# A change to a kernel

A Trainium2 kernel in raw Bass. Each change is traced through the code before it is run; then its result is given, and at the end why.

## The inputs

From the reference program:

~~~python
D_MODEL = 1024
BATCH = 1
SEQ = 512
DEPTH = 1
DEC_BATCH = 8
DEC_SEQ = 1
PAST_LEN = 4096
PAGE_SIZE = 128
N_META = 16
D_MIX = 2 * D_MODEL
SSD_WIDTH = D_MODEL // 1
SSD_HEAD_DIM = 64
SSD_HEADS = SSD_WIDTH // SSD_HEAD_DIM
SSD_GROUPS = 2
SSD_HPG = SSD_HEADS // SSD_GROUPS
SSD_STATE = 128
SSD_CONV = 4
SSD_CHUNK = 128
SSD_CONV_DIM = SSD_WIDTH + 2 * SSD_GROUPS * SSD_STATE
S5_WIDTH = D_MIX - SSD_WIDTH
S5_GROUP_CH = 16
S5_GROUPS = S5_WIDTH // S5_GROUP_CH
S5_STATE = 64
IN_COLS = SSD_WIDTH + SSD_CONV_DIM + SSD_HEADS + S5_WIDTH
MOE_GROUPS = 4
MOE_EPG = 8
MOE_EXPERTS = MOE_GROUPS * MOE_EPG
MOE_TOP_K = 2
MOE_D_FF = 512
EPS = 1e-6
kernel_name = 'hymba_ssd_s5_hiermoe_step'
~~~

The reference program's inputs, by name, type and shape:

~~~text
x_prompt: float32 [1, 512, 1024]
x_sample: float32 [8, 1, 1024]
state_ssd_conv: float32 [1, 8, 3, 1536]
state_ssd_ssm: float32 [1, 8, 16, 64, 128]
state_s5_re: float32 [1, 8, 64, 64]
state_s5_im: float32 [1, 8, 64, 64]
meta_tokens: float32 [16, 1024]
norm_mix: float32 [1, 1024]
w_in: float32 [1, 1024, 3600]
conv_w: float32 [1, 4, 1536]
conv_b: float32 [1, 1536]
dt_bias: float32 [1, 16]
a_log: float32 [1, 16]
d_ssd: float32 [1, 16]
ssd_norm: float32 [1, 1024]
s5_a_re: float32 [1, 64, 64]
s5_a_im: float32 [1, 64, 64]
s5_log_dt: float32 [1, 64]
s5_b_re: float32 [1, 64, 64, 16]
s5_b_im: float32 [1, 64, 64, 16]
s5_c_re: float32 [1, 64, 16, 64]
s5_c_im: float32 [1, 64, 16, 64]
s5_d: float32 [1, 64, 16]
w_glu: float32 [1, 1024, 1024]
b_glu: float32 [1, 1024]
s5_norm: float32 [1, 1024]
w_out: float32 [1, 2048, 1024]
norm_ffn: float32 [1, 1024]
router_coarse_w: float32 [1, 1024, 4]
router_coarse_b: float32 [1, 4]
router_fine_w: float32 [1, 4, 1024, 8]
router_fine_b: float32 [1, 4, 8]
w_gate: float32 [1, 32, 1024, 512]
w_up: float32 [1, 32, 1024, 512]
w_down: float32 [1, 32, 512, 1024]
norm_final: float32 [1024]
~~~

## The kernel

This version passes the check below. Parts that the changes do not touch are left out, as marked.

~~~python
from contextlib import ExitStack
import numpy as np
import concourse.bass as bass
from concourse import mybir
F32 = mybir.dt.float32
BF16 = mybir.dt.bfloat16
I32 = mybir.dt.int32
ACT = mybir.ActivationFunctionType
ALU = mybir.AluOpType
AX = mybir.AxisListType
P = 128
D = 1024
KD = D // P
SEQ = 512
META = 16
NP_ = META + SEQ
NS = 8
N = NP_ + NS
SPLIT = 264
HALVES = ((0, SPLIT), (SPLIT, N))
TT = [(i * P, min(P, N - i * P)) for i in range(5)]
CH = [(i * P, min(P, NP_ - i * P)) for i in range(5)]
EPS = 1e-6
HEADS, HD, NSTATE, CONV = 16, 64, 128, 4
XBC = 12
G5, C5, S5 = 64, 16, 64
J = 8
# ... lines 28 to 30 left out
UC = COL_S7 + NS
WIN = 96
YC = COL_S7
E, EPG, EG, FF = 32, 8, 4, 512
T = 64
MAXT = E + (2 * N) // (T + 1)
IDXC = 56
RING = 4
WBUF = 3
E_LOOP = E // WBUF
PF_GMIX, PF_CW, PF_CB, PF_D, PF_GSSD, PF_GS5, PF_BGLU, PF_ALOG, PF_N = 0, 8, 56, 68, 76, 84, 92, 100, 108
C_ID, C_TRI, C_SGN, C_M0, C_M1, C_VAL, C_TOK, C_IO, C_N = 0, 128, 256, 257, 258, 259, 264, 269, 333
MAGIC = 12582912.0
TWO_PI_HI, TWO_PI_MID = 6.28125, 0.0019340515136718750
TWO_PI_LO = 2 * np.pi - TWO_PI_HI - TWO_PI_MID
PI_F = 3.1415925
def build(nc, a):
    ctx = ExitStack()
    with ctx:
        def sb(name, shape, dt=F32):
            return ctx.enter_context(nc.sbuf_tensor("sb_" + name, shape, dt))
        def sem(name):
            return ctx.enter_context(nc.semaphore(name))
        def scratch(name, shape, dt=F32):
            return nc.dram_tensor(name, shape, dt, kind="Internal").ap()
        u_scr = scratch("u_scr", [D, N])
        q_scr = scratch("q_scr", [J, G5 * 2 * S5])
        y_scr = scratch("y_scr", [D, N])
        x2_scr = scratch("x2_scr", [N, D])
        ye_scr = scratch("ye_scr", [(MAXT + RING) * T, D])
        arena = sb("arena", [P, 47408])
        def part(off, *shape, p=(0, P)):
            n = int(np.prod(shape))
            v = arena[p[0]:p[1], off:off + n]
            if len(shape) == 1:
                return v
            names = "abcd"[:len(shape)]
            return v.rearrange(f"p ({' '.join(names)}) -> p {' '.join(names)}",
                               **{k: s for k, s in zip(names, shape)})
# ... lines 70 to 79 left out
        U = part(14944, 5328)
# ... lines 81 to 90 left out
        QB = part(39216, 32, 2, S5)
        BT = part(43312, 32, 2, S5)
# ... lines 93 to 95 left out
        def tv(i):
            return part(tmp + G5 * i, G5)
# ... lines 98 to 106 left out
        ySSD = xcX
# ... lines 108 to 110 left out
        bcb = [part(25984 + 512 * i, 4, NSTATE) for i in range(NS)]
        yraw = part(14944, 8, N)
        yg = part(0, KD, N)
        sig = part(30832, KD, N)
        sq = part(39920, KD, N)
        wo = [part(14944, KD, 512), part(4288, KD, 512)]
        W_off = [35120, 22640, 10352]
        Wg = [part(o, KD, FF) for o in W_off]
        Wu = [part(o + 4096, KD, FF) for o in W_off]
        Wd = [part(o + 8192, 4, D) for o in W_off]
        xg = [part(4288 + 1024 * i, D, p=(0, T)) for i in range(RING)]
        oh_row, oh_tile = part(4288, 10, T), part(4928, 10, IDXC)
        xst = part(8384, D, p=(0, T))
# ... lines 124 to 132 left out
        rt = [21232]
        def small(*shape):
            rt[0] += int(np.prod(shape))
            return part(rt[0] - int(np.prod(shape)), *shape)
# ... lines 137 to 143 left out
        G = [part(10352 + 1024 * i, D) for i in range(10)]
        gfin = part(20592, D)
        cst = sb("cst", [P, C_N])
        pf = sb("pf", [P, PF_N])
# ... lines 148 to 153 left out
        rmsN = kxf[:, D:D + N]
# ... lines 155 to 181 left out
        ps = ctx.enter_context(nc.psum_tensor("ps", [P, 8, 512], F32))
        ident = cst[:, C_ID:C_ID + P]
        tri = cst[:, C_TRI:C_TRI + P]
        def bc(ap, axis, n):
            v = ap.unsqueeze(axis)
            return v.broadcast_to([*v.shape[:axis], n, *v.shape[axis + 1:]])
# ... lines 188 to 192 left out
        ones_set, sq_done, ms_done, root_in, root_out = (sem(x) for x in (
            "ones_set", "sq_done", "ms_done", "root_in", "root_out"))
        xn_done = sem("xn_done")
        dve, pool, act = sem("dve_order"), sem("pool_order"), sem("act_order")
        s5_act, s5_dve = sem("s5_act"), sem("s5_dve")
        pow_done, wt_done, wp_done, bb_done, q_done = (sem(x) for x in (
            "pow_done", "wt_done", "wp_done", "bb_done", "q_done"))
        k_mm, k_ev, qt_mm, qt_ev, q_st = (sem(x) for x in ("k_mm", "k_ev", "qt_mm", "qt_ev", "q_st"))
        u_st = [sem(f"u_st{i}") for i in range(2)]
        u_ld, u_zero, h_zero, t_zero, t_ld, h0_ld = (sem(x) for x in (
            "u_ld", "u_zero", "h_zero", "t_zero", "t_ld", "h0_ld"))
        qb_ld = [sem(f"qb_ld{i}") for i in range(2)]
        v_done, v_mm, v_ev = sem("v_done"), sem("v_mm"), sem("v_ev")
        lc_mm, lc_ev = sem("lc_mm"), sem("lc_ev")
        raw_done, conv_done, silu_done = sem("raw_done"), sem("conv_done"), sem("silu_done")
        h_done, y5_mm, y5_ev, y5_st = sem("h_done"), sem("y5_mm"), sem("y5_ev"), sem("y5_st")
        outs = sem("outs")
        s5_out = sem("s5_out")
        dt_mm, dt_ev, dtt_mm, dt_done = sem("dt_mm"), sem("dt_ev"), sem("dtt_mm"), sem("dt_done")
        sa_mm, sa_evd, sa_eva, de_in, de_out = (sem(x) for x in ("sa_mm", "sa_evd", "sa_eva", "de_in", "de_out"))
        cb_mm, l_in, l_exp, e2_done, m_done, cs_done = (sem(x) for x in (
            "cb_mm", "l_in", "l_exp", "e2_done", "m_done", "cs_done"))
        y_mm, y_ev, st_mm, st_ev, z_done, ssm_out = (sem(x) for x in (
            "y_mm", "y_ev", "st_mm", "st_ev", "z_done", "ssm_out"))
        ds_mm, ds_ev, ea_out, bcs_mm, bcs_ev = (sem(x) for x in ("ds_mm", "ds_ev", "ea_out", "bcs_mm", "bcs_ev"))
        h0s_ld = [sem(f"h0s_ld{i}") for i in range(2)]
        h0s_st = [sem(f"h0s_st{i}") for i in range(2)]
        hn_done = sem("hn_done")
        zs_done, gt_done, ys_done = sem("zs_done"), sem("gt_done"), sem("ys_done")
        yraw_ld, smv_done = sem("yraw_ld"), sem("smv_done")
        gelu_done, y2_done = sem("gelu_done"), sem("y2_done")
        wo_ld = [sem(f"wo_ld{i}") for i in range(2)]
        x1_ld, o_mm, o_ev = sem("x1_ld"), sem("o_mm"), sem("o_ev")
        gfin_ld = sem("gfin_ld")
        moe_ld, xs_sq, x2_done, x2_st, x2t_mm, x2t_ev, lg_mm, lg_ev, lgt_mm, lg_done = (
            sem(x) for x in ("moe_ld", "xs_sq", "x2_done", "x2_st", "x2t_mm",
                             "x2t_ev", "lg_mm", "lg_ev", "lgt_mm", "lg_done"))
        r_in, r_out, ob_done, rank_mm, slot_done, oh_done, tab_mm, tab_ev = (sem(x) for x in (
            "r_in", "r_out", "ob_done", "rank_mm", "slot_done", "oh_done", "tab_mm", "tab_ev"))
        wg_ld = [sem(f"wg_ld{i}") for i in range(WBUF)]
        wu_ld = [sem(f"wu_ld{i}") for i in range(WBUF)]
        wd_ld = [sem(f"wd_ld{i}") for i in range(WBUF)]
        gath = [sem(f"gath{i}") for i in range(RING)]
# ... lines 236 to 240 left out
        gsrc = a["w_gate"].rearrange("e (p k) n -> e p k n", k=KD)
        usrc = a["w_up"].rearrange("e (p k) n -> e p k n", k=KD)
        dsrc = a["w_down"].rearrange("e (k p) n -> e p k n", k=4)
        def conv_tile(i):
            return 8 + i if i < 4 else i - 4
        def conv_dst(i):
            return xcB[:, i, :] if i < 4 else xcX[:, i - 4, :]
        NW = 36
        def tile_bound(eng, i, least):
            return eng.value_load(cum[0:1, i], min_val=least, max_val=MAXT)
        block = ctx.enter_context(nc.Block())
        @block.sync
        def _(sp):
            sp.dma_start(cst[:], a["consts"]).then_inc(ld_const, 16)
            sp.dma_start(pf[:], a["pf"]).then_inc(ld_const, 16)
            for i in range(2):
                sp.dma_start(xT[:, 4 * i:4 * i + 4, :],
# ... lines 258 to 270 left out
            def ring_load(w):
                sp.wait_ge(wide_done, w - 2)
                src = a["wi"][w] if w < 28 else a["wglu"][w - 28]
                sp.dma_start(ring[w % 3], src.rearrange("p (k n) -> p k n", k=KD)).then_inc(ring_full[w % 3], 16)
# ... lines 275 to 299 left out
            def qb_loads(half):
                for j in range(J):
                    sp.dma_start(QB[16 * j:16 * j + 16],
                                 q_scr[j, 4096 * half:4096 * half + 4096].partition_broadcast(16)
                                 .rearrange("q (g r s) -> q g r s", g=32, r=2)).then_inc(qb_ld[half], 16)
                    sp.dma_start(BT[16 * j:16 * j + 16],
                                 a["s5bt"][:, 4096 * half:4096 * half + 4096]
                                 .rearrange("q (g r s) -> q g r s", g=32, r=2)).then_inc(qb_ld[half], 16)
# ... lines 308 to 316 left out
            def toeplitz(r):
                for j in range(J):
                    sp.dma_start(Tm[16 * j:16 * j + 16, r::4, j:J, :],
                                 Kx[32 * r:32 * r + 16, :, 0:J - j, :]).then_inc(t_ld, 16)
# ... lines 321 to 345 left out
            wsrc = a["w_out"].rearrange("(k p) n -> p k n", p=P)
            def wo_load(q):
                sp.dma_start(wo[q % 2], wsrc[:, 8 * (q // 2):8 * (q // 2) + 8,
                                             512 * (q % 2):512 * (q % 2) + 512]).then_inc(wo_ld[q % 2], 16)
            sp.wait_ge(gelu_done, 8)
            wo_load(0)
            sp.wait_ge(st_ev, 5)
            sp.dma_start(a["o_ssm_p"], Hs.rearrange("p h d -> p (h d)")).then_inc(ssm_out, 16)
            for w in range(31, NW):
                ring_load(w)
            sp.wait_ge(y2_done, 8)
            sp.wait_ge(ssm_out, 16)
            for i, (t0, n) in enumerate(TT):
                sp.dma_start(x1[i][0:n], a["xtok"][t0:t0 + n, :]).then_inc(x1_ld, 16)
            sp.wait_ge(wide_done, NW)
            wo_load(1)
            sp.wait_ge(gt_done, 1)
            sp.dma_start(gffn, a["gffn"].partition_broadcast(P)).then_inc(moe_ld, 16)
            sp.dma_start(wr, a["wr"].rearrange("p (k n) -> p k n", k=KD)).then_inc(moe_ld, 16)
            for s in range(2):
                sp.wait_ge(h0s_st[s], 64)
            sp.dma_start(Wg[1], gsrc[1]).then_inc(wg_ld[1], 16)
            sp.dma_start(Wu[1], usrc[1]).then_inc(wu_ld[1], 16)
            sp.wait_ge(o_mm, 5)
            wo_load(2)
            sp.wait_ge(ms_done, 3)
            sp.dma_start(Wg[0], gsrc[0]).then_inc(wg_ld[0], 16)
            sp.dma_start(Wu[0], usrc[0]).then_inc(wu_ld[0], 16)
            sp.dma_start(Wd[0], dsrc[0]).then_inc(wd_ld[0], 16)
            sp.wait_ge(o_mm, 10)
            wo_load(3)
            sp.dma_start(Wg[2], gsrc[2]).then_inc(wg_ld[2], 16)
            sp.wait_ge(o_mm, 15)
            sp.dma_start(Wu[2], usrc[2]).then_inc(wu_ld[2], 16)
            sp.wait_ge(o_mm, 20)
            sp.wait_ge(x2_st, 80)
            sp.dma_start(Wd[1], dsrc[1]).then_inc(wd_ld[1], 16)
            sp.wait_ge(tab_ev, 1)
            sp.wait_ge(gath[RING - 1], 16)
            sp.dma_start(Wd[2], dsrc[2]).then_inc(wd_ld[2], 16)
            def load_expert(s, gate_src, up_src, down_src, before):
                done = tile_bound(sp, before, 1)
                sp.wait_ge(umm, done)
                sp.dma_start(Wg[s], gate_src).then_inc(wg_ld[s], 16)
                sp.dma_start(Wu[s], up_src).then_inc(wu_ld[s], 16)
                sp.wait_ge(dmm, done + 1)
                sp.dma_start(Wd[s], down_src).then_inc(wd_ld[s], 16)
# ... lines 393 to 395 left out
                    load_expert(s, *(w[bass.ds(e, 1)].rearrange("a p k n -> (a p) k n") for w in (gsrc, usrc, dsrc)),
                                bass.ds(e - (WBUF - 1), 1))
            for e in range(E_LOOP * WBUF, E):
                load_expert(e % WBUF, gsrc[e], usrc[e], dsrc[e], slice(e - WBUF + 1, e - WBUF + 2))
            done = tile_bound(sp, slice(E_LOOP * WBUF, E_LOOP * WBUF + 1), 1)
            sp.wait_ge(dmm, done + 1)
            sp.dma_start(gfin, a["gfin"].partition_broadcast(P)).then_inc(gfin_ld, 16)
        @block.gpsimd
        def _(pl):
            cnt = [0]
            def link(ins):
                cnt[0] += 1
                ins.then_inc(pool, 1)
                pl.wait_ge(pool, cnt[0])
            nc.gpsimd.memset(U, 0.0).then_inc(u_zero, 1)
            pl.wait_ge(ld_stk, 16)
            pl.wait_ge(pow_done, 1)
            nc.gpsimd.tensor_tensor(Wt, bc(stk[:, 1], 2, J + 1), bc(Pim.rearrange("p t g -> p g t"), 3, C5),
                                    ALU.mult).then_inc(wt_done, 1)
            pl.wait_ge(wp_done, 1)
            HA = part(HA_off, 76, G5)
            nc.gpsimd.memset(HA[:, 75], 0.0)
            nc.gpsimd.memset(HA[:, 0], 0.0).then_inc(h_zero, 1)
            pl.dma_start(HA[:, COL_S0:COL_S0 + NS].rearrange("p b g -> p (b g)"),
                         a["h0s5"].rearrange("r s b -> (r s) b")).then_inc(h0_ld, 16)
            pl.wait_ge(v_done, 2)
            nc.gpsimd.memset(Tm, 0.0).then_inc(t_zero, 1)
            lo, hi = slice(0, 64), slice(64, 128)
            pl.wait_ge(h0_ld, 16)
            pl.wait_ge(v_ev, 16)
            pl.wait_ge(h_zero, 1)
            for c in range(NC5):
                here, nxt = HA[:, c], HA[:, c + 1]
                link(nc.gpsimd.tensor_tensor(rec[:, 0], Aj[:, 0, 0], here, ALU.mult))
                link(nc.gpsimd.tensor_tensor(rec[lo, 1], Aj[hi, 0, 1], here[hi], ALU.mult))
                link(nc.gpsimd.tensor_tensor(rec[hi, 1], Aj[lo, 0, 1], here[lo], ALU.mult))
                link(nc.gpsimd.tensor_tensor(nxt, nxt, rec[:, 0], ALU.add))
# ... lines 433 to 437 left out
            link(nc.gpsimd.tensor_tensor(smp[hi], bc(Aj[lo, 1, 1], 1, NS), h0v[lo], ALU.mult))
            nc.gpsimd.tensor_tensor(sst[:], sst[:], smp, ALU.add).then_inc(h_done, 1)
            pl.wait_ge(h_done, 1)
            pl.dma_start(a["o_s5p"].rearrange("r s g -> (r s) g"), HA[:, NC5]).then_inc(s5_out, 16)
            pl.dma_start(a["o_s5s"].rearrange("r s g -> (r s) g"), sst[:].rearrange("p b g -> p (b g)")).then_inc(s5_out, 16)
            pl.wait_ge(ea_out, 1)
# ... lines 444 to 448 left out
            for b in range(NS):
# ... lines 450 to 454 left out
                link(nc.gpsimd.tensor_tensor(smt, h0b[s], bc(eA[:, :, b], 2, NSTATE), ALU.mult))
                nc.gpsimd.tensor_tensor(h0b[s], smt, smu, ALU.add).then_inc(hn_done, 1)
                pl.wait_ge(hn_done, b + 1)
                pl.dma_start(hout[b], h0b[s]).then_inc(h0s_st[s], 16)
                if 1 <= b < NS - 1:
                    pl.wait_ge(h0s_st[1 - s], 16 * ((b - 1) // 2 + 1))
                    pl.wait_ge(smv_done, b)
                    pl.dma_start(h0b[1 - s], hin[b + 1]).then_inc(h0s_ld[1 - s], 16)
            pl.wait_ge(tab_ev, 1)
            pl.wait_ge(x2_st, 80)
            for u in range(RING):
                link(nc.gpsimd.tensor_copy(idc[u], idx[:, u:u + 1]))
                nc.gpsimd.indirect_dma_start(xg[u], None, x2_scr,
                                             bass.IndirectOffsetOnAxis(ap=idc[u], axis=0)).then_inc(gath[u], 16)
            nt = tile_bound(pl, slice(E, E + 1), E)
            with pl.Fori(0, (nt + RING - 1) // RING) as it:
                for u in range(RING):
                    pl.wait_ge(staged, it * RING + u + 1)
                    pl.nop(nofuse=True)
                    nc.gpsimd.tensor_copy(idc[u], idx[:, bass.ds(it * RING + u + RING, 1)]).then_inc(idc_done, 1)
                    pl.wait_ge(idc_done, it * RING + u + 1)
                    pl.nop(nofuse=True)
# ... lines 477 to 489 left out
        def _(pe):
            mm = nc.tensor.matmul
            def wide(w):
                src = xn if w < 28 else yg
                pe.wait_ge(ring_full[w % 3], 16 * (w // 3 + 1))
                if w >= 2:
                    pe.wait_ge(wide_free[w % 2], w // 2)
                if w == 28:
                    pe.wait_ge(gelu_done, 8)
                b0 = 2 * (w % 2)
                for k in range(KD):
                    if w == 0:
                        pe.wait_ge(xn_done, k + 1)
                    for h, (t0, t1) in enumerate(HALVES):
                        last = mm(ps[:, b0 + h, 0:t1 - t0], ring[w % 3][:, k, :], src[:, k, t0:t1],
                                  start=k == 0, stop=k == KD - 1)
                last.then_inc(wide_done, 1)
            def mean_square(src, done, each):
                for k in range(KD):
                    if each is not None:
                        pe.wait_ge(each, k + 1)
                    for h, (t0, t1) in enumerate(HALVES):
                        last = mm(ps[:, 4 + h, 0:t1 - t0], ones[:], src[:, k, t0:t1], start=k == 0, stop=k == KD - 1)
                last.then_inc(done, 1)
# ... lines 514 to 537 left out
            def state_inputs(rd):
                if rd % 8 == 0:
                    pe.wait_ge(v_done, rd // 8 + 1)
                if rd >= 2:
                    pe.wait_ge(v_ev, rd - 1)
                for q in range(4):
                    g = 4 * rd + q
                    last = mm(ps[:, 4 + rd % 2, q * WIN:q * WIN + WIN], Vm[:, g % 32], U[:, g * UC:g * UC + WIN],
                              start=True, stop=True)
                last.then_inc(v_mm, 1)
# ... lines 548 to 585 left out
            def state_outputs():
                pe.wait_ge(h_done, 1)
                pe.wait_ge(y_ev, 2)
                HAv = arena[:, HA_off:HA_off + WIN * G5].rearrange("p (c g) -> p g c", g=G5)
                for rd in range(16):
                    if rd >= 2:
                        pe.wait_ge(y5_ev, rd - 1)
                    for q in range(4):
                        g = 4 * rd + q
                        last = mm(ps[:, 4 + rd % 2, q * WIN:q * WIN + WIN], Wp[:, g, 1:J + 1, :], HAv[:, g, :],
                                  start=True, stop=True)
                    last.then_inc(y5_mm, 1)
            def sample_bc():
                pe.wait_ge(st_ev, 2)
                for i in range(4):
                    last = nc.tensor.transpose(ps[0:24, 7, i * P:(i + 1) * P], xcB[:, i, 4 * P:N], ident)
                last.then_inc(bcs_mm, 1)
                pe.wait_ge(y5_ev, 16)
                for b in range(NS):
                    pe.wait_ge(bcs_ev, max(1, b - 2))
                    mm(ps[:, 4 + b % 4, :], cst[0:24, C_ID + 16 + b:C_ID + 17 + b].broadcast_to([24, P]), bts[0:24],
                       start=True, stop=True).then_inc(bcs_mm, 1)
                pe.wait_ge(bcs_ev, 9)
# ... lines 609 to 623 left out
            def ssd_b(c):
                n = CH[c][1]
                pe.wait_ge(sa_evd, c + 1)
                pe.wait_ge(sa_eva, c + 1)
                for h in range(HEADS):
                    last = mm(ps[:, 4 + h // 4, (h % 4) * P:(h % 4) * P + n],
                              dav[0:n, c, h:h + 1].broadcast_to([n, P]), tri[0:n, 0:n], start=True, stop=True)
                last.then_inc(cb_mm, 1)
            def ssd_c(c):
# ... lines 633 to 636 left out
                for i in range(8):
# ... lines 638 to 641 left out
                    for r in range(2) if c else ():
                        h = 2 * i + r
                        last = mm(ps[64 * r:64 * r + 64, 4 + i // 4, (i % 4) * P:(i % 4) * P + n],
                                  Hs[:, h, :], E2[:, h, 0:n], start=False, stop=True)
                last.then_inc(y_mm, 1)
                for g in range(2):
                    last = mm(ps[:, 6 + g, :], btok[0:n, g, :], xde[0:n, 8 * g:8 * g + 8, :], start=True, stop=True)
                last.then_inc(st_mm, 1)
            pe.wait_ge(silu_done, XBC)
            for c in range(5):
# ... lines 652 to 662 left out
                wide(w)
            pe.wait_ge(sq_done, 16)
            mean_square(sq, ms_done, None)
            for w in range(32, 36):
                wide(w)
            def project_tile(q, i):
                src = ySSD if q < 2 else sig
                if i == 0:
                    pe.wait_ge(wo_ld[q % 2], 16 * (q // 2 + 1))
                t0, n = TT[i]
                o = 5 * q + i
                if o >= 4:
                    pe.wait_ge(o_ev, o - 3)
                for k in range(KD):
                    last = mm(ps[0:n, o % 4, :], src[:, k, t0:t0 + n], wo[q % 2][:, k, :], start=k == 0, stop=k == KD - 1)
                last.then_inc(o_mm, 1)
            def project(q):
                for i in range(5):
                    project_tile(q, i)
            pe.wait_ge(wide_free[0], 18)
            pe.wait_ge(wide_free[1], 18)
            pe.wait_ge(ys_done, 1)
            project(0)
            pe.wait_ge(sq_done, 24)
            mean_square(sq, ms_done, None)
            project(1)
            pe.wait_ge(ys_done, 2)
            project(2)
            def x2_transposes(i):
                n = TT[i][1]
                pe.wait_ge(x2_done, i + 1)
                if i:
                    pe.wait_ge(x2t_ev, i)
                for k in range(KD):
                    last = nc.tensor.transpose(ps[:, 4 + k // 4, (k % 4) * P:(k % 4) * P + n], x2[0:n, k * P:(k + 1) * P],
                                               cst[0:n, C_ID:C_ID + n])
                last.then_inc(x2t_mm, 1)
            def logits(i):
                n = TT[i][1]
                if i == 0:
                    pe.wait_ge(moe_ld, 32)
                else:
                    pe.wait_ge(lg_ev, i)
                pe.wait_ge(x2t_ev, i + 1)
                for k in range(KD):
                    last = mm(ps[0:36, 6, 0:n], wr[:, k, :], x2T[:, k, 0:n], start=k == 0, stop=k == KD - 1)
                last.then_inc(lg_mm, 1)
            def logits_back(i):
                n = TT[i][1]
                pe.wait_ge(lg_ev, i + 1)
                nc.tensor.transpose(ps[0:n, 7, i * 36:(i + 1) * 36], lgs[:, 0:n], cst[0:36, C_ID:C_ID + 36]).then_inc(lgt_mm, 1)
# ... lines 714 to 732 left out
            def x_transposes(q):
                pe.wait_ge(staged, q + 1)
                pe.nop(nofuse=True)
                for k in range(KD):
                    last = nc.tensor.transpose(ps[:, 2, k * T:(k + 1) * T], xst[:, k::KD], cst[0:T, C_ID:C_ID + T])
                last.then_inc(xtr, 1)
# ... lines 739 to 786 left out
        def _(ac):
            act_ = nc.scalar.activation
            cnt = [0]
            def link(ins):
                cnt[0] += 1
                ins.then_inc(act, 1)
                ac.wait_ge(act, cnt[0])
# ... lines 794 to 806 left out
            def evac_u(w):
                ac.wait_ge(wide_done, w + 1)
                if w >= 2:
                    ac.wait_ge(u_st[w % 2], 16 * (w // 2))
                b0 = 2 * (w % 2)
                dst = uD[w % 2]
                dj = dst[:, 0:NP_].rearrange("p (j m) -> p j m", j=J)
                act_(dj[:, :, 0:33], ps[:, b0, 0:SPLIT].rearrange("p (m j) -> p j m", j=J), ACT.Copy)
                act_(dj[:, :, 33:66], ps[:, b0 + 1, 0:SPLIT].rearrange("p (m j) -> p j m", j=J), ACT.Copy)
                act_(dst[:, NP_:N], ps[:, b0 + 1, SPLIT:N - SPLIT], ACT.Copy).then_inc(wide_free[w % 2], 1)
                ac.wait_ge(wide_free[w % 2], w // 2 + 1)
                ac.dma_start(u_scr[w * P:(w + 1) * P, :], dst).then_inc(u_st[w % 2], 16)
# ... lines 819 to 837 left out
            def conv_silu(i):
                ac.wait_ge(conv_done, i + 1)
                dst = conv_dst(i)
                act_(dst, dst, ACT.Silu).then_inc(silu_done, 1)
# ... lines 842 to 847 left out
            def states_evac(rd):
                ac.wait_ge(v_mm, rd + 1)
                src = ps[:, 4 + rd % 2, 0:4 * WIN].rearrange("p (q c) -> p q c", q=4)
                act_(part(HA_off, 76, G5)[:, 1:67, 4 * rd:4 * rd + 4].rearrange("p c g -> p g c"), src[:, :, 0:NC5], ACT.Copy)
                act_(sst[:, :, 4 * rd:4 * rd + 4].rearrange("p c g -> p g c"), src[:, :, COL_S7:COL_S7 + NS],
                     ACT.Copy).then_inc(v_ev, 1)
# ... lines 854 to 875 left out
            def z_evac(w):
                ac.wait_ge(wide_done, w + 1)
                b0 = 2 * (w % 2)
                act_(zT[:, w - 20, 0:SPLIT], ps[:, b0, 0:SPLIT], ACT.Copy)
                act_(zT[:, w - 20, SPLIT:N], ps[:, b0 + 1, 0:N - SPLIT], ACT.Copy).then_inc(wide_free[w % 2], 1)
            for c in range(5):
# ... lines 882 to 897 left out
                if c == 1:
                    ac.wait_ge(bcs_mm, 1)
                    ac.wait_ge(s5_out, 32)
                    act_(bts[0:24], ps[0:24, 7, :].rearrange("p (a q) -> p a q", a=4), ACT.Copy).then_inc(bcs_ev, 1)
                    for b in range(NS):
                        ac.wait_ge(bcs_mm, b + 2)
                        act_(bcb[b], ps[:, 4 + b % 4, :].rearrange("p (a q) -> p a q", a=4), ACT.Copy).then_inc(bcs_ev, 1)
                if c == 3:
                    ac.wait_ge(yraw_ld, 16)
# ... lines 907 to 911 left out
            ac.wait_ge(gt_done, 1)
            for k in range(KD):
                act_(sq[:, k, :], ySSD[:, k, :], ACT.Square).then_inc(sq_done, 1)
            def norm_root(i):
                ac.wait_ge(root_in, i + 2)
                act_(rmsN, rmsN, ACT.Sqrt).then_inc(root_out, 1)
            for w in range(28, 36):
                ac.wait_ge(wide_done, w + 1)
                b0 = 2 * (w % 2)
                i = w - 28
                act_(sig[:, i, 0:SPLIT], ps[:, b0, 0:SPLIT], ACT.Sigmoid, bias=pf[:, PF_BGLU + i:PF_BGLU + i + 1])
                act_(sig[:, i, SPLIT:N], ps[:, b0 + 1, 0:N - SPLIT], ACT.Sigmoid,
                     bias=pf[:, PF_BGLU + i:PF_BGLU + i + 1]).then_inc(wide_free[w % 2], 1)
                if w == 31:
                    norm_root(0)
            ac.wait_ge(ys_done, 1)
            for k in range(KD):
                ac.wait_ge(y2_done, k + 1)
                act_(sq[:, k, :], sig[:, k, :], ACT.Square).then_inc(sq_done, 1)
            norm_root(1)
            def moe_norm(i):
                n = TT[i][1]
                ac.wait_ge(o_ev, 15 + i + 1)
                if i:
                    ac.wait_ge(xs_sq, i)
                act_(junk[0:n], x1[i][0:n], ACT.Square, accum_out=ssum[0:n, i:i + 1]).then_inc(xs_sq, 1)
                ac.wait_ge(root_in, 4 + i)
                act_(ssum[:, i:i + 1], ssum[:, i:i + 1], ACT.Sqrt).then_inc(root_out, 1)
            def x2_store(i):
                t0, n = TT[i]
                ac.wait_ge(x2_done, i + 1)
                ac.dma_start(x2_scr[t0:t0 + n, :], x2[0:n, :]).then_inc(x2_st, 16)
            def x2_evac(i):
                n = TT[i][1]
                ac.wait_ge(x2t_mm, i + 1)
                if i:
                    ac.wait_ge(lg_mm, i)
                for h in range(2):
                    last = act_(x2T[:, 4 * h:4 * h + 4, 0:n],
                                ps[:, 4 + h, :].rearrange("p (k t) -> p k t", k=4)[:, :, 0:n], ACT.Copy)
                last.then_inc(x2t_ev, 1)
            def logits_evac(i):
                n = TT[i][1]
                ac.wait_ge(lg_mm, i + 1)
                if i:
                    ac.wait_ge(lgt_mm, i)
                act_(lgs[:, 0:n], ps[0:36, 6, 0:n], ACT.Identity, bias=brc[:]).then_inc(lg_ev, 1)
            for i in range(7):
                if i < 5:
# ... lines 961 to 1010 left out
        def _(dv):
            V = nc.vector
            cnt = [0]
            def link(ins):
                cnt[0] += 1
                ins.then_inc(dve, 1)
                dv.wait_ge(dve, cnt[0])
            def tt(o, x, y, op):
                link(V.tensor_tensor(o, x, y, op))
            def ts(o, x, s1, s2, op0, op1=None):
                if op1 is None:
                    link(V.tensor_scalar(o, x, s1, None, op0))
                else:
                    link(V.tensor_scalar(o, x, s1, s2, op0, op1))
            def stt(o, x, s, y, op0, op1):
                link(V.scalar_tensor_tensor(o, x, s, y, op0, op1))
# ... lines 1027 to 1032 left out
            def root(rms, want):
                for h, (t0, t1) in enumerate(HALVES):
                    last = V.tensor_scalar(rms[:, t0:t1], ps[:, 4 + h, 0:t1 - t0], 1.0 / D, EPS, ALU.mult, ALU.add)
                last.then_inc(root_in, 1)
                dv.wait_ge(root_out, want)
                link(V.reciprocal(rms, rms))
# ... lines 1039 to 1116 left out
            def make_v(half):
                dv.wait_ge(qb_ld[half], 256)
                if half:
                    dv.wait_ge(v_mm, 8)
                tt(Vm, QB, BT, ALU.mult)
                tt(Vm[:, :, 0, :], Vm[:, :, 0, :], Vm[:, :, 1, :], ALU.subtract)
                tt(QB, QB, BT[:, :, ::-1, :], ALU.mult)
                V.tensor_tensor(Vm[:, :, 1, :], QB[:, :, 0, :], QB[:, :, 1, :], ALU.add).then_inc(v_done, 1)
# ... lines 1125 to 1179 left out
            def sample_c(b):
                dv.wait_ge(hn_done, b + 1)
                tt(smv.rearrange("p (g i) n -> p g i n", g=2), bc(bcb[b][:, 2:4], 2, 4),
                   h0b[b % 2].rearrange("p (g i) n -> p g i n", g=2), ALU.mult)
                V.tensor_reduce(ysm[:, b, :], smv, AX.X, ALU.add).then_inc(smv_done, 1)
                dv.wait_ge(smv_done, b + 1)
            Ug = U[:, 0:G5 * UC].rearrange("p (g c) -> p g c", g=G5)
            dv.wait_ge(lc_mm, 16)
            for c in range(5):
# ... lines 1189 to 1223 left out
                for i in range(8):
                    last = V.scalar_tensor_tensor(ySSD[:, i, t0:t0 + n], xcX[:, i, t0:t0 + n], pf[:, PF_D + i:PF_D + i + 1],
                                                  ps[:, 4 + i // 4, (i % 4) * P:(i % 4) * P + n], ALU.mult, ALU.add)
                last.then_inc(y_ev, 1)
                dv.wait_ge(st_mm, c + 1)
                for g in range(2):
                    hs, pg = Hs[:, 8 * g:8 * g + 8, :], ps[:, 6 + g, :].rearrange("p (h d) -> p h d", d=HD)
                    if c == 0:
                        last = V.tensor_copy(hs, pg)
                    else:
                        tt(hs, hs, bc(dev[:, 1, 8 * g:8 * g + 8], 2, HD), ALU.mult)
                        last = V.tensor_tensor(hs, hs, pg, ALU.add)
                last.then_inc(st_ev, 1)
                if c == 1:
                    for rd in range(16):
# ... lines 1239 to 1247 left out
            dv.wait_ge(zs_done, 1)
            dv.wait_ge(y_ev, 5)
            V.tensor_tensor(ySSD, ySSD, zT, ALU.mult).then_inc(gt_done, 1)
            def norm(i, src, gcol):
                dv.wait_ge(ms_done, i + 2)
                root(rmsN, i + 2)
                for k in range(KD):
                    last = V.scalar_tensor_tensor(src[:, k, :], src[:, k, :], pf[:, gcol + k:gcol + k + 1], rmsN,
                                                  ALU.mult, ALU.mult)
                last.then_inc(ys_done, 1)
            for k in range(KD):
                dv.wait_ge(wide_free[k % 2], (28 + k) // 2 + 1)
                V.tensor_tensor(sig[:, k, :], sig[:, k, :], yg[:, k, :], ALU.mult).then_inc(y2_done, 1)
                if k == 3:
                    norm(0, ySSD, PF_GSSD)
            def residual_tile(q, i):
                n = TT[i][1]
                o = 5 * q + i
                dv.wait_ge(o_mm, o + 1)
                xs_ = x1[i][0:n, 512 * (q % 2):512 * (q % 2) + 512]
                V.tensor_tensor(xs_, xs_, ps[0:n, o % 4, :], ALU.add).then_inc(o_ev, 1)
            def residual(q):
                for i in range(5):
                    residual_tile(q, i)
            def token_root(i, want):
                s_ = ssum[:, i:i + 1]
                V.tensor_scalar(s_, s_, 1.0 / D, EPS, ALU.mult, ALU.add).then_inc(root_in, 1)
                dv.wait_ge(root_out, want)
                link(V.reciprocal(s_, s_))
            dv.wait_ge(x1_ld, 80)
            residual(0)
            norm(1, sig, PF_GS5)
            for q in range(1, 3):
                residual(q)
            def moe_norm(i):
                n = TT[i][1]
                dv.wait_ge(xs_sq, i + 1)
                token_root(i, 4 + i)
                if i:
                    dv.wait_ge(x2t_mm, i)
                    dv.wait_ge(x2_st, 16 * i)
                V.scalar_tensor_tensor(x2[0:n, :], x1[i][0:n], ssum[0:n, i:i + 1], gffn[0:n, :],
                                       ALU.mult, ALU.mult).then_inc(x2_done, 1)
            dv.wait_ge(moe_ld, 32)
            for i in range(5):
                residual_tile(3, i)
                moe_norm(i)
            link(V.memset(lgt, 0.0))
            dv.wait_ge(lgt_mm, 5)
            link(V.tensor_copy(lgt[:, 0:4, :], ps[:, 7, 0:144].rearrange("p (i c) -> p i c", i=4)))
            link(V.tensor_copy(lgt[0:24, 4, :], ps[0:24, 7, 144:180]))
            lc = lgt[:, :, 0:EG]
            lf = lgt[:, :, EG:36].rearrange("p i (g e) -> p i g e", g=EG)
            io4, io8 = bc(cst[:, C_IO:C_IO + EG], 1, 5), bc(cst[:, C_IO:C_IO + EPG], 1, 5)
            def first_max(src, m, hot, tmp, iot, w):
                link(V.tensor_reduce(m, src, AX.X, ALU.max))
                tt(tmp, src, bc(m, 2, w), ALU.is_equal)
                ts(tmp, tmp, -99.0, 99.0, ALU.mult, ALU.add)
                tt(tmp, tmp, iot, ALU.add)
                link(V.tensor_reduce(r5, tmp, AX.X, ALU.min))
                tt(hot, iot, bc(r5, 2, w), ALU.is_equal)
# ... lines 1309 to 1378 left out
            def final_norm(i):
                n = TT[i][1]
                dv.wait_ge(xs_sq, 5 + i + 1)
                token_root(i, 9 + i)
                V.scalar_tensor_tensor(x1[i][0:n], x1[i][0:n], ssum[0:n, i:i + 1], gfin[0:n, :],
                                       ALU.mult, ALU.mult).then_inc(fo_done, 1)
            dv.wait_ge(gfin_ld, 16)
            for i, (t0, n) in enumerate(TT):
                dv.wait_ge(gy[i], 32)
                xs_ = x1[i][0:n]
                stt(xs_, G[2 * i][0:n], gate[0:n, 0, i:i + 1], xs_, ALU.mult, ALU.add)
                V.scalar_tensor_tensor(xs_, G[2 * i + 1][0:n], gate[0:n, 1, i:i + 1], xs_,
                                       ALU.mult, ALU.add).then_inc(fin_done, 1)
# ... lines 1392 to 1394 left out
def kernel(**inputs):
# ... lines 1396 to 1400 left out
    def feat(v):
        v = v.reshape(v.shape[0] // P, P, -1)
        return np.ascontiguousarray(v.transpose(1, 0, 2)).reshape(P, -1)
    def tiles(w):
        w = w.reshape(KD, P, w.shape[1] // P, P)
        return np.ascontiguousarray(w.transpose(2, 1, 0, 3)).reshape(w.shape[2], P, KD * P)
# ... lines 1407 to 1410 left out
    pf = np.concatenate([
        feat(x["norm_mix"][0]), feat(t(x["conv_w"][0])), feat(x["conv_b"][0]), feat(np.repeat(x["d_ssd"][0], HD)),
        feat(x["ssd_norm"][0]), feat(x["s5_norm"][0]), feat(x["b_glu"][0]), feat(np.repeat(x["a_log"][0], HD))], 1)
# ... lines 1414 to 1449 left out
    a = {k: nc.dram_tensor(k, v.shape, mybir.dt.from_np(v.dtype), kind="ExternalInput").ap() for k, v in ins.items()}
    a |= {k: nc.dram_tensor(k, s, F32, kind="ExternalOutput").ap() for k, s in outs.items()}
# ... lines 1452 to 1467 left out
~~~

## The check

Each version is built for the chip and then run in the instruction-level simulator with its race detector on. The run must end, and the outputs must be finite and agree with the reference within bounds. A version can fail by a data race, a semaphore race, a deadlock, NaN or inf, wrong values, a read of memory that it has not written, or a refusal by the build. The simulator fills memory that was never written with NaN and refuses most reads of bytes that still belong to an earlier tile.

## Change 1, to the kernel above

~~~diff
--- before.py
+++ after.py
@@ -3,6 +3,7 @@
 import concourse.bass as bass
 from concourse import mybir
 F32 = mybir.dt.float32
+F32R = mybir.dt.float32r
 BF16 = mybir.dt.bfloat16
 I32 = mybir.dt.int32
 ACT = mybir.ActivationFunctionType
@@ -58,7 +59,10 @@
         y_scr = scratch("y_scr", [D, N])
         x2_scr = scratch("x2_scr", [N, D])
         ye_scr = scratch("ye_scr", [(MAXT + RING) * T, D])
+        arena_at = nc.sbuf_base
         arena = sb("arena", [P, 47408])
+        def rounded(name, off, *shape):
+            return nc.alloc_sbuf_tensor_at("sb_" + name, [P, *shape], F32R, offset=arena_at + 4 * off)
         def part(off, *shape, p=(0, P)):
             n = int(np.prod(shape))
             v = arena[p[0]:p[1], off:off + n]
@@ -114,6 +118,10 @@
         sig = part(30832, KD, N)
         sq = part(39920, KD, N)
         wo = [part(14944, KD, 512), part(4288, KD, 512)]
+        wo_hi, wo_lo, y_hi, y_lo = (
+            [rounded(f"{name}{i}", off, KD, w) for i, off in enumerate(offs)] for name, w, offs in (
+                ("wo_hi", 512, (26736, 35120)), ("wo_lo", 512, (14944, 4288)),
+                ("y_hi", N, (22448, 39920)), ("y_lo", N, (10656, 30832))))
         W_off = [35120, 22640, 10352]
         Wg = [part(o, KD, FF) for o in W_off]
         Wu = [part(o + 4096, KD, FF) for o in W_off]
@@ -199,8 +207,8 @@
             "pow_done", "wt_done", "wp_done", "bb_done", "q_done"))
         k_mm, k_ev, qt_mm, qt_ev, q_st = (sem(x) for x in ("k_mm", "k_ev", "qt_mm", "qt_ev", "q_st"))
         u_st = [sem(f"u_st{i}") for i in range(2)]
-        u_ld, u_zero, h_zero, t_zero, t_ld, h0_ld = (sem(x) for x in (
-            "u_ld", "u_zero", "h_zero", "t_zero", "t_ld", "h0_ld"))
+        u_ld, u_zero, t_zero, t_ld, h0_ld = (sem(x) for x in (
+            "u_ld", "u_zero", "t_zero", "t_ld", "h0_ld"))
         qb_ld = [sem(f"qb_ld{i}") for i in range(2)]
         v_done, v_mm, v_ev = sem("v_done"), sem("v_mm"), sem("v_ev")
         lc_mm, lc_ev = sem("lc_mm"), sem("lc_ev")
@@ -212,8 +220,8 @@
         sa_mm, sa_evd, sa_eva, de_in, de_out = (sem(x) for x in ("sa_mm", "sa_evd", "sa_eva", "de_in", "de_out"))
         cb_mm, l_in, l_exp, e2_done, m_done, cs_done = (sem(x) for x in (
             "cb_mm", "l_in", "l_exp", "e2_done", "m_done", "cs_done"))
-        y_mm, y_ev, st_mm, st_ev, z_done, ssm_out = (sem(x) for x in (
-            "y_mm", "y_ev", "st_mm", "st_ev", "z_done", "ssm_out"))
+        y_mm, y_ev, st_mm, st_ev, ssm_out = (sem(x) for x in (
+            "y_mm", "y_ev", "st_mm", "st_ev", "ssm_out"))
         ds_mm, ds_ev, ea_out, bcs_mm, bcs_ev = (sem(x) for x in ("ds_mm", "ds_ev", "ea_out", "bcs_mm", "bcs_ev"))
         h0s_ld = [sem(f"h0s_ld{i}") for i in range(2)]
         h0s_st = [sem(f"h0s_st{i}") for i in range(2)]
@@ -222,11 +230,11 @@
         yraw_ld, smv_done = sem("yraw_ld"), sem("smv_done")
         gelu_done, y2_done = sem("gelu_done"), sem("y2_done")
         wo_ld = [sem(f"wo_ld{i}") for i in range(2)]
+        wo_hid, wo_lod, yn_done, yh_done = sem("wo_hid"), sem("wo_lod"), sem("yn_done"), sem("yh_done")
         x1_ld, o_mm, o_ev = sem("x1_ld"), sem("o_mm"), sem("o_ev")
-        gfin_ld = sem("gfin_ld")
-        moe_ld, xs_sq, x2_done, x2_st, x2t_mm, x2t_ev, lg_mm, lg_ev, lgt_mm, lg_done = (
+        moe_ld, xs_sq, x2_done, x2_st, x2t_mm, x2t_ev, lg_mm, lg_ev, lgt_mm = (
             sem(x) for x in ("moe_ld", "xs_sq", "x2_done", "x2_st", "x2t_mm",
-                             "x2t_ev", "lg_mm", "lg_ev", "lgt_mm", "lg_done"))
+                             "x2t_ev", "lg_mm", "lg_ev", "lgt_mm"))
         r_in, r_out, ob_done, rank_mm, slot_done, oh_done, tab_mm, tab_ev = (sem(x) for x in (
             "r_in", "r_out", "ob_done", "rank_mm", "slot_done", "oh_done", "tab_mm", "tab_ev"))
         wg_ld = [sem(f"wg_ld{i}") for i in range(WBUF)]
@@ -362,23 +370,19 @@
             sp.wait_ge(gt_done, 1)
             sp.dma_start(gffn, a["gffn"].partition_broadcast(P)).then_inc(moe_ld, 16)
             sp.dma_start(wr, a["wr"].rearrange("p (k n) -> p k n", k=KD)).then_inc(moe_ld, 16)
-            for s in range(2):
-                sp.wait_ge(h0s_st[s], 64)
-            sp.dma_start(Wg[1], gsrc[1]).then_inc(wg_ld[1], 16)
-            sp.dma_start(Wu[1], usrc[1]).then_inc(wu_ld[1], 16)
             sp.wait_ge(o_mm, 5)
             wo_load(2)
-            sp.wait_ge(ms_done, 3)
+            sp.wait_ge(o_mm, 10)
+            wo_load(3)
+            sp.dma_start(Wg[1], gsrc[1]).then_inc(wg_ld[1], 16)
+            sp.dma_start(Wg[2], gsrc[2]).then_inc(wg_ld[2], 16)
+            sp.wait_ge(o_mm, 15)
+            sp.dma_start(Wu[1], usrc[1]).then_inc(wu_ld[1], 16)
+            sp.dma_start(Wu[2], usrc[2]).then_inc(wu_ld[2], 16)
+            sp.wait_ge(o_mm, 20)
             sp.dma_start(Wg[0], gsrc[0]).then_inc(wg_ld[0], 16)
             sp.dma_start(Wu[0], usrc[0]).then_inc(wu_ld[0], 16)
             sp.dma_start(Wd[0], dsrc[0]).then_inc(wd_ld[0], 16)
-            sp.wait_ge(o_mm, 10)
-            wo_load(3)
-            sp.dma_start(Wg[2], gsrc[2]).then_inc(wg_ld[2], 16)
-            sp.wait_ge(o_mm, 15)
-            sp.dma_start(Wu[2], usrc[2]).then_inc(wu_ld[2], 16)
-            sp.wait_ge(o_mm, 20)
-            sp.wait_ge(x2_st, 80)
             sp.dma_start(Wd[1], dsrc[1]).then_inc(wd_ld[1], 16)
             sp.wait_ge(tab_ev, 1)
             sp.wait_ge(gath[RING - 1], 16)
@@ -399,7 +403,7 @@
                 load_expert(e % WBUF, gsrc[e], usrc[e], dsrc[e], slice(e - WBUF + 1, e - WBUF + 2))
             done = tile_bound(sp, slice(E_LOOP * WBUF, E_LOOP * WBUF + 1), 1)
             sp.wait_ge(dmm, done + 1)
-            sp.dma_start(gfin, a["gfin"].partition_broadcast(P)).then_inc(gfin_ld, 16)
+            sp.dma_start(gfin, a["gfin"].partition_broadcast(P)).then_inc(moe_ld, 16)
         @block.gpsimd
         def _(pl):
             cnt = [0]
@@ -415,7 +419,7 @@
             pl.wait_ge(wp_done, 1)
             HA = part(HA_off, 76, G5)
             nc.gpsimd.memset(HA[:, 75], 0.0)
-            nc.gpsimd.memset(HA[:, 0], 0.0).then_inc(h_zero, 1)
+            link(nc.gpsimd.memset(HA[:, 0], 0.0))
             pl.dma_start(HA[:, COL_S0:COL_S0 + NS].rearrange("p b g -> p (b g)"),
                          a["h0s5"].rearrange("r s b -> (r s) b")).then_inc(h0_ld, 16)
             pl.wait_ge(v_done, 2)
@@ -423,7 +427,6 @@
             lo, hi = slice(0, 64), slice(64, 128)
             pl.wait_ge(h0_ld, 16)
             pl.wait_ge(v_ev, 16)
-            pl.wait_ge(h_zero, 1)
             for c in range(NC5):
                 here, nxt = HA[:, c], HA[:, c + 1]
                 link(nc.gpsimd.tensor_tensor(rec[:, 0], Aj[:, 0, 0], here, ALU.mult))
@@ -460,6 +463,9 @@
                     pl.wait_ge(h0s_st[1 - s], 16 * ((b - 1) // 2 + 1))
                     pl.wait_ge(smv_done, b)
                     pl.dma_start(h0b[1 - s], hin[b + 1]).then_inc(h0s_ld[1 - s], 16)
+            for q in range(4):
+                pl.wait_ge(wo_hid, q + 1)
+                nc.gpsimd.tensor_tensor(wo_lo[q % 2][:], wo[q % 2], wo_hi[q % 2][:].bitcast(F32), ALU.subtract).then_inc(wo_lod, 1)
             pl.wait_ge(tab_ev, 1)
             pl.wait_ge(x2_st, 80)
             for u in range(RING):
@@ -666,15 +672,17 @@
             for w in range(32, 36):
                 wide(w)
             def project_tile(q, i):
-                src = ySSD if q < 2 else sig
+                yh, yl, wh, wl = y_hi[q // 2], y_lo[q // 2], wo_hi[q % 2], wo_lo[q % 2]
                 if i == 0:
-                    pe.wait_ge(wo_ld[q % 2], 16 * (q // 2 + 1))
+                    pe.wait_ge(wo_lod, q + 1)
                 t0, n = TT[i]
                 o = 5 * q + i
                 if o >= 4:
                     pe.wait_ge(o_ev, o - 3)
                 for k in range(KD):
-                    last = mm(ps[0:n, o % 4, :], src[:, k, t0:t0 + n], wo[q % 2][:, k, :], start=k == 0, stop=k == KD - 1)
+                    for j, (y_, w_) in enumerate(((yh, wh), (yh, wl), (yl, wh))):
+                        last = mm(ps[0:n, o % 4, :], y_[:, k, t0:t0 + n], w_[:, k, :],
+                                  start=k == 0 and j == 0, stop=k == KD - 1 and j == 2)
                 last.then_inc(o_mm, 1)
             def project(q):
                 for i in range(5):
@@ -915,6 +923,16 @@
             def norm_root(i):
                 ac.wait_ge(root_in, i + 2)
                 act_(rmsN, rmsN, ACT.Sqrt).then_inc(root_out, 1)
+            def high_parts(i, src):
+                for k in range(KD):
+                    ac.wait_ge(yn_done, 8 * i + k + 1)
+                    act_(y_hi[i][:, k, :], src[:, k, :], ACT.Copy).then_inc(yh_done, 1)
+            def wo_high(q):
+                ac.wait_ge(wo_ld[q % 2], 16 * (q // 2 + 1))
+                act_(wo_hi[q % 2][:], wo[q % 2], ACT.Copy).then_inc(wo_hid, 1)
+            for s_ in range(2):
+                ac.wait_ge(h0s_st[s_], 64)
+            wo_high(0)
             for w in range(28, 36):
                 ac.wait_ge(wide_done, w + 1)
                 b0 = 2 * (w % 2)
@@ -924,11 +942,17 @@
                      bias=pf[:, PF_BGLU + i:PF_BGLU + i + 1]).then_inc(wide_free[w % 2], 1)
                 if w == 31:
                     norm_root(0)
-            ac.wait_ge(ys_done, 1)
+                if w == 32:
+                    high_parts(0, ySSD)
+            ac.wait_ge(ms_done, 2)
             for k in range(KD):
                 ac.wait_ge(y2_done, k + 1)
                 act_(sq[:, k, :], sig[:, k, :], ACT.Square).then_inc(sq_done, 1)
+            wo_high(1)
             norm_root(1)
+            high_parts(1, sig)
+            wo_high(2)
+            wo_high(3)
             def moe_norm(i):
                 n = TT[i][1]
                 ac.wait_ge(o_ev, 15 + i + 1)
@@ -1252,14 +1276,20 @@
                 dv.wait_ge(ms_done, i + 2)
                 root(rmsN, i + 2)
                 for k in range(KD):
-                    last = V.scalar_tensor_tensor(src[:, k, :], src[:, k, :], pf[:, gcol + k:gcol + k + 1], rmsN,
-                                                  ALU.mult, ALU.mult)
+                    V.scalar_tensor_tensor(src[:, k, :], src[:, k, :], pf[:, gcol + k:gcol + k + 1], rmsN,
+                                           ALU.mult, ALU.mult).then_inc(yn_done, 1)
+            def low_parts(i, src):
+                for k in range(KD):
+                    dv.wait_ge(yh_done, 8 * i + k + 1)
+                    last = V.tensor_tensor(y_lo[i][:, k, :], src[:, k, :], y_hi[i][:, k, :].bitcast(F32), ALU.subtract)
                 last.then_inc(ys_done, 1)
             for k in range(KD):
                 dv.wait_ge(wide_free[k % 2], (28 + k) // 2 + 1)
                 V.tensor_tensor(sig[:, k, :], sig[:, k, :], yg[:, k, :], ALU.mult).then_inc(y2_done, 1)
                 if k == 3:
                     norm(0, ySSD, PF_GSSD)
+                if k == 5:
+                    low_parts(0, ySSD)
             def residual_tile(q, i):
                 n = TT[i][1]
                 o = 5 * q + i
@@ -1277,6 +1307,7 @@
             dv.wait_ge(x1_ld, 80)
             residual(0)
             norm(1, sig, PF_GS5)
+            low_parts(1, sig)
             for q in range(1, 3):
                 residual(q)
             def moe_norm(i):
@@ -1382,7 +1413,7 @@
                 token_root(i, 9 + i)
                 V.scalar_tensor_tensor(x1[i][0:n], x1[i][0:n], ssum[0:n, i:i + 1], gfin[0:n, :],
                                        ALU.mult, ALU.mult).then_inc(fo_done, 1)
-            dv.wait_ge(gfin_ld, 16)
+            dv.wait_ge(moe_ld, 48)
             for i, (t0, n) in enumerate(TT):
                 dv.wait_ge(gy[i], 32)
                 xs_ = x1[i][0:n]
~~~

### Trace

1. Hunks in order.
 - `F32R` is added, with `arena_at` and `rounded`, which lay float32r tensors over arena bytes.
 - `wo_hi`, `wo_lo`, `y_hi`, `y_lo` are placed at arena offsets.
 - Semaphores: `h_zero`, `z_done`, `gfin_ld`, `lg_done` go; `wo_hid`, `wo_lod`, `yn_done`, `yh_done` come.
 - SP: expert loads are reordered; the `h0s_st`, `ms_done` and `x2_st` waits go; `gfin` increments `moe_ld`.
 - Pool: the `HA[:, 0]` memset is linked; four `wo_lo` subtractions are added.
 - PE: each projection step becomes three matmuls in banks 0 to 3.
 - ACT: `wo_high` and `high_parts` are added, and the `ys_done` wait becomes `ms_done, 2`.
 - DVE: `norm` increments `yn_done`, `low_parts` increments `ys_done`, and the final wait is `moe_ld, 48`.

2. Semaphore count. Four leave and four arrive, so the total is unchanged. No printed wait on a removed name remains.

3. Addresses, in floats, with N = 536 and KD*N = 4288.
 - `wo_hi0` 26736..30832, `wo_hi1` 35120..39216.
 - `wo_lo0` 14944..19040 and `wo_lo1` 4288..8384 are exactly `wo[0]` and `wo[1]`.
 - `y_hi0` 22448..26736; `y_hi1` 39920..44208 is exactly `sq`.
 - `y_lo0` 10656..14944; `y_lo1` 30832..35120 is exactly `sig`.
 - All end below 47408, so no new space is taken. `xcX` is placed in a line left out, so whether `y_lo0` is exactly `ySSD` is not shown. It lies in the span that `Wg[2]` and `Wu[2]` cover.

4. What did `wo_hi0` and `y_hi0` replace? `bcb` spans 25984..30080. ACT waits `gt_done`, then `ac.wait_ge(h0s_st[s_], 64)` for both slots; eight stores split four and four give 64 each. Each store follows `hn_done`, so Pool's arithmetic is finished. DVE's own use, `sample_c`, waits on `hn_done`; its call site is left out, but `gt_done` comes from code after that loop. The earlier kernel put `Wg[1]`, `Wu[1]` over 22640..30832 after those same waits. It also waited `ssm_out` and `wide_done, NW`. Could the ring buffers lie there? `wo_load(1)` waits for `wide_done, NW` and fills 4288..8384, which suggests the ring is there, but the lines are left out. The strip 22448..22640 and the place of `Hs` remain unseen too.

5. First `wo` trips. SP loads `wo[0]`, taking `wo_ld[0]` to 16. ACT `wo_high(0)` waits 16, writes `wo_hi0`, `wo_hid` = 1. Pool waits 1, subtracts in place, `wo_lod` = 1. PE waits 1 before o = 0. Middle trip, q = 2: SP waits `o_mm, 5` before overwriting `wo[0]`. ACT waits `wo_ld[0]` 32, so project(0) has finished reading `wo_hi0` and `wo_lo0`, and Pool's first subtraction precedes it through `wo_lod`. Last trip, q = 3: SP waits `o_mm, 10`, ACT waits `wo_ld[1]` 32, then `wo_hid` = `wo_lod` = 4. Every overwrite has a chain.

6. The first `y` half. DVE at k = 3 enters `norm(0)`, needing `ms_done` 2, which PE gives after wide 31 and `sq_done` 16. ACT does `norm_root(0)` after w = 31. DVE then increments `yn_done` to 8. ACT evacuates w = 32 and copies eight slices, taking `yh_done` to 8. DVE k = 4 needs `wide_free[0]` 17, which w = 32 gave before the copies; k = 5 needs `wide_free[1]` 17 from w = 33, after them. `low_parts(0)` then runs. Is its same-engine read of `src[:, k, :]` unordered with the norm write? `yh_done` k+1 comes from ACT after `yn_done` k+1, so that write has completed. ACT's read of the slice also precedes the in-place overwrite. This matters because the Trainium skill states that VectorE's drain does not make a same-engine read-after-write safe.

7. The second half. ACT waits `ms_done, 2` before rewriting `sq`, whose PE readers are then done. Banks 4 and 5 are reused by the third `mean_square` only after `sq_done` 24; ACT had passed `yn_done` 8 by then, so DVE's `root` read is complete. `high_parts(1)` writes `y_hi1` over `sq`. It needs `yn_done` 9 and up, hence `ms_done` 3, so PE's last reads of `sq` are finished. `ys_done` = 2 gates project(2). For `wo_hi1`, ACT has already evacuated w = 35.

8. Does the cross-engine order deadlock? Project(0) needs `ys_done` 1 and `wo_lod` 1, both obtained without project output. `wo_high(1)` needs SP's load after `wide_done` 36. ACT next needs `root_in` 3, reached after residual(0) and `ms_done` 3. Project(1) reaches o = 9 and needs `o_ev` 6, which follows `norm(1)` and `low_parts(1)`; ACT serves `norm_root(1)` and `high_parts(1)` before blocking on `wo_high(2)` and `wo_high(3)`. The latter needs `o_mm` 10, which DVE residual(1) permits. ACT's own `moe_norm` needs `o_ev` 16 later still. No cycle closes.

9. SP expert loads. `Wg[1]` (22640..26736) and `Wg[2]` (10352..14448) follow `o_mm` 10, the end of `y_hi0` and `y_lo0`. `Wu[1]` and `Wu[2]` cover `wo_hi0` and `wo_lo0` and follow `o_mm` 15. `Wg[0]`, `Wu[0]`, `Wd[0]`, `Wd[1]` cover `wo_hi1`, `y_hi1`, `y_lo1` and follow 20. Does dropping `x2_st, 80` expose `x2` under `Wd[1]` (30832..34928)? DVE writes `x2` for tile 0 after `o_ev` 16, while project(3) still reads `sig` there, so a working kernel cannot have `x2` in it. `Wd[2]` still waits for `gath[RING - 1]`, issued by Pool after its own `x2_st, 80`.

10. Merged semaphores. The `moe_ld` waits at 32 cover the two early loads; `gfin` is issued after `dmm`, downstream of both logits and routing. So 48 counts all three and cannot satisfy 32 early. The linked Pool memset waits for its own count at once, which is stricter than before.

11. Operand legality. ACT and Pool write 4-byte SBUF elements and Pool touches no PSUM. PE's pair is float32r on both sides, with 512 moving columns in one bank. `start` falls only on k = 0, j = 0 and `stop` only on k = 7, j = 2. The subtractions read the rounded halves through `bitcast(F32)`. Numerically hi·hi + hi·lo + lo·hi drops only lo·lo, which is small. The Trainium skill states no alignment of float32r beyond element size; the rounded tensors have producers that write that dtype under those names.

12. Weighing. No printed line yields a race, a cycle or a wrong count. The riskiest new access is ACT's early write to `y_hi0`/`wo_hi0`, covered by `ac.wait_ge(h0s_st[s_], 64)` after `gt_done`. What remains is the unprinted placement of small tiles, the ring and `Hs`, and builder acceptance of the aliased float32r tensors. The forecast is a pass.

Verdict before the run: it passes the check (chance of passing: 72 in 100).

### Result

The version was refused by the build.

~~~text
AssertionError: SBUF tensor sb_wo_hi0_49 offset=123425 not aligned to 32
  line 1483, in kernel: build(nc, a)
  line 121, in build: wo_hi, wo_lo, y_hi, y_lo = (
  line 122, in <genexpr>: [rounded(f"{name}{i}", off, KD, w) for i, off in enumerate(offs)] for name, w, offs in (
  line 65, in rounded: return nc.alloc_sbuf_tensor_at("sb_" + name, [P, *shape], F32R, offset=arena_at + 4 * off)
~~~

## Trying a fix

The build refuses `sb_wo_hi0_49` because its byte offset 123425 is not a multiple of 32. `rounded` computes `arena_at + 4 * off`; for `wo_hi0`, `off` is 26736, so 4 * 26736 = 106944 and `arena_at` is 16481, one byte past 515 * 32. The added line `arena_at = nc.sbuf_base` takes the base before `arena` is allocated, and that base is unaligned. The allocator likely rounds it up for `arena`, so even the intended aliasing would be off. A repair must supply the aligned start, 16512, which is a multiple of 32, 64 and 128. All eight float offsets are multiples of 8, so they add multiples of 32 bytes. Rounding the shared base mends every view; changing individual offsets would separate views from their `part` slices.

~~~diff
--- before.py
+++ after.py
@@ -60,5 +60,5 @@
         x2_scr = scratch("x2_scr", [N, D])
         ye_scr = scratch("ye_scr", [(MAXT + RING) * T, D])
-        arena_at = nc.sbuf_base
+        arena_at = (nc.sbuf_base + 31) // 32 * 32
         arena = sb("arena", [P, 47408])
         def rounded(name, off, *shape):
~~~

The base becomes 16512 and `wo_hi0` lands at 123456, or 3858 * 32; the other seven views are aligned too, so this assertion goes. The arithmetic adds no space or semaphore count. The risk is that `arena` starts elsewhere, which would misplace every view, or that a later stage faults on a fault hidden so far, such as unseen tiles under `y_hi0` or float32r operands. The synchronisation traced above holds, so a pass is more likely. Chance of passing: 77 in 100.

The patched version passed the check.

The run confirms that the rounded base lets the build accept all eight tensors placed by address, and the patched version passes the simulator and its race detector; it was not run on a chip. The patch cures the fault for the check: it corrects the address itself. It gives up no overlap and no part of the change. The try calls the allocator's rounding for `arena` likely; no printed line shows it, though the pass supports it.

## Why change 1 failed

The rule comes from the message: the builder requires a tensor placed by address as `rounded` places it here to start at a multiple of 32 bytes. Before the change no printed line placed a tensor at a computed address. `wo`, `sig` and `sq` were slices that `part` cut from `arena`, so they followed the allocator's own placement. On a base that is rounded up as the allocator likely does, the views and the `part` slices name the same bytes; without rounding, the views would likely have begun 31 bytes early.

On a chip. The build refuses this version, so no program exists and nothing reaches a chip.

The trace in hindsight. Step 3 went wrong. It wrote "`wo_lo0` 14944..19040 and `wo_lo1` 4288..8384 are exactly `wo[0]` and `wo[1]`", reckoning in floats relative to the arena. It assumed that `arena_at` is the byte where `arena` starts, and never formed an absolute byte offset.

Step 11 came near: it raised alignment, at element size, but did not apply any alignment to `offset=arena_at + 4 * off`. The term `4 * off` is safe; `arena_at` has no rounding, and it is read before `sb("arena", ...)` is called, so any padding that call inserts is missed. Those two printed lines show an assumption that nothing in the code guarantees. The exact remainder is known only from the message.

Step 12 named builder acceptance as a leftover without tying it to an address. The first run stopped in the build and tested none of the semaphore counts and wait chains in steps 2 and 5 to 10. The patched version ran to the end with them unchanged and showed no race, no deadlock and no wrong value.

To carry over. When a change places a tensor at a fixed byte address derived from an allocator's current base, check that the sum of base and offset meets the builder's alignment, and check that the base is where the neighbouring allocation really starts.
